# A change to a kernel

A Trainium2 kernel in raw Bass. Each change is traced through the code before it is run; then its result is given, and at the end why.

## The inputs

From the reference program:

~~~python
D_MODEL = 2048
BATCH = 1
SEQ = 512
DEPTH = 1
DEC_BATCH = 8
DEC_SEQ = 1
PAST_LEN = 4096
PAGE_SIZE = 128
N_GROUPS = 4
G_WIDTH = D_MODEL // N_GROUPS
A_CONV = 3
RET_HEADS = 4
RET_DK = G_WIDTH // RET_HEADS
RET_DV = G_WIDTH // RET_HEADS
RET_CHUNK = 128
ROPE_BASE = 10000.0
RWKV_HEAD = 64
RWKV_HEADS = G_WIDTH // RWKV_HEAD
W_LORA = 64
A_LORA = 64
G_LORA = 128
SHIFT_W = 3 * G_WIDTH + W_LORA + A_LORA + G_LORA
RWKV_GN_EPS = 64e-5
D_CONV = 31
N_MEM = 256
XA_HEADS = 4
XA_HD = D_MODEL // XA_HEADS
D_FF = 4 * D_MODEL
A_COLS = 3 * G_WIDTH
B_COLS = 4 * G_WIDTH
C_COLS = SHIFT_W
D_COLS = 2 * G_WIDTH
P_IN = A_COLS + B_COLS + C_COLS + D_COLS
EPS = 1e-6
kernel_name = 'hybrid_parallel_groups_decoder_step'
~~~

The reference program's inputs, by name, type and shape:

~~~text
x_prompt: float32 [1, 512, 2048]
x_sample: float32 [8, 1, 2048]
mem_prompt: float32 [1, 256, 2048]
state_conv_a: float32 [1, 8, 2, 512]
state_ret: float32 [1, 8, 4, 128, 128]
state_shift: float32 [1, 8, 1792]
state_wkv: float32 [1, 8, 8, 64, 64]
state_conv_d: float32 [1, 8, 30, 512]
cache_mem_k: float32 [1, 8, 256, 4, 512]
cache_mem_v: float32 [1, 8, 256, 4, 512]
g_mix: float32 [1, 2048]
w_in: float32 [1, 2048, 6400]
conv_a_w: float32 [1, 3, 512]
mu_c: float32 [1, 1792]
w0: float32 [1, 512]
w2: float32 [1, 64, 512]
a0: float32 [1, 512]
a2: float32 [1, 64, 512]
g2: float32 [1, 128, 512]
k_k: float32 [1, 512]
k_a: float32 [1, 512]
r_k: float32 [1, 512]
lnx_g: float32 [1, 512]
lnx_b: float32 [1, 512]
conv_d_w: float32 [1, 31, 512]
conv_d_b: float32 [1, 512]
ln_d_g: float32 [1, 512]
ln_d_b: float32 [1, 512]
w_out: float32 [1, 2048, 2048]
g_xa: float32 [1, 2048]
g_mem: float32 [1, 2048]
wq_x: float32 [1, 2048, 2048]
wk_x: float32 [1, 2048, 2048]
wv_x: float32 [1, 2048, 2048]
wo_x: float32 [1, 2048, 2048]
g_mlp: float32 [1, 2048]
w_up: float32 [1, 2048, 8192]
w_down: float32 [1, 8192, 2048]
g_final: float32 [2048]
~~~

## The kernel

This version passes the check below. Parts that the changes do not touch are left out, as marked.

~~~python
from contextlib import ExitStack
import numpy as np
import concourse.bass as bass
from concourse import mybir
F32 = mybir.dt.float32
F32R = mybir.dt.float32r
ACT = mybir.ActivationFunctionType
ALU = mybir.AluOpType
AX = mybir.AxisListType.X
P = 128
DM = 2048
KT = DM // P
NP = 512
NS = 8
T = NP + NS
H2 = T // 2
NM = 256
G = 512
GT = G // P
UK = 8
RING = 4
NA_T, NB_T, NC_T, ND_T = 12, 16, 14, 8
IN_T = NA_T + NB_T + NC_T + ND_T
C0, B0, D0, A0 = 0, NC_T, NC_T + NB_T, NC_T + NB_T + ND_T
FB = 8
FT = 4 * DM // P // FB
U_KV = 0
U_IN = U_KV + 2 * 2 * KT
U_OUT = U_IN + 2 * IN_T
U_Q = U_OUT + 2 * KT
U_O = U_Q + 2 * KT
U_MLP = U_O + 2 * KT
UNITS = U_MLP + FB * (2 * FT + KT)
CH = 64
LEVELS = 6
RC = 128
# ... lines 37 to 46 left out
PRM_W = _col
def constants():
# ... lines 49 to 54 left out
    blk = np.zeros((P, P), f)
# ... lines 56 to 90 left out
CST = {}
_col = 0
for _n, _a in constants().items():
    CST[_n] = (_col, _a.shape[1])
    _col += _a.shape[1]
CST_W = _col
W_COLS = 38400
# ... lines 98 to 101 left out
OFF_STG = OFF_SQ + 2 * T
OFF_MISC = OFF_STG + 2 * T
# ... lines 104 to 106 left out
class Lane:
    def __init__(self, eng, sem):
        self.eng, self.sem, self.n, self.base = eng, sem, 0, 0
    def done(self, ins):
        self.n += 1
        ins.then_inc(self.sem, 1)
        self.eng.wait_ge(self.sem, self.base + self.n)
    def tell(self, ins, sem, value):
        ins.then_inc(sem, 1)
        self.eng.wait_ge(sem, value)
def program(nc, A, O):
    ctx = ExitStack()
    with ctx:
        sems = {}
        def S(name):
            if name not in sems:
                sems[name] = ctx.enter_context(nc.semaphore(name))
            return sems[name]
        def at(kind, name):
            parts = ("mem", "x", "o", "m", "f") if kind in ("sq", "acc") else ("mem", "x", "y", "o", "a", "m")
            return parts.index(name) * (KT + (kind == "acc"))
        def sb(name, shape, dt=F32):
            return ctx.enter_context(nc.sbuf_tensor(name, shape, dt))
        raw = sb("raw", [P, RING, UK * P])
        hi = sb("hi", [P, RING, UK * P], F32R)
        lo = sb("lo", [P, RING, UK * P], F32R)
        prm = sb("prm", [P, PRM_W])
        ident, ones, swap, blk, eye2 = (sb(n, [P, CST[n][1]]) for n in ("ident", "ones", "swap", "blk", "eye2"))
        m_lt, m_le, m_lv, notfirst, epst = (sb(n, [P, CST[n][1]]) for n in ("m_lt", "m_le", "m_lv", "notfirst", "eps"))
        with nc.sbuf_tensor("work", [P, W_COLS], F32) as work:
            pass
# ... lines 138 to 145 stand in the diff
        def wk(off, *dims):
            n = int(np.prod(dims))
            v = work[:, off:off + n]
            if len(dims) == 2:
                v = v.rearrange("p (a b) -> p a b", a=dims[0])
            if len(dims) == 3:
                v = v.rearrange("p (a b c) -> p a b c", a=dims[0], b=dims[1])
            if len(dims) == 4:
                v = v.rearrange("p (a b c d) -> p a b c d", a=dims[0], b=dims[1], c=dims[2])
            return v
        def pr(name, j):
# ... lines 157 to 162 stand in the diff
        stg = wk(OFF_STG, 2, T)
        Y = wk(OFF_Y, KT, T)
        def halves(ap):
            return ap.rearrange("p (h t) -> p h t", h=2)
        def tile(ap, n):
            if isinstance(n, int):
                return ap[:, n, :]
            return ap[:, bass.ds(n, 1), :].rearrange("p a t -> p (a t)")
        def gphalf(par):
            return gp[:, par, :, 0:H2]
        raw_landed = [S(f"raw_landed{s}") for s in range(RING)]
        hi_ready, lo_ready, unit_done, evac = S("hi_ready"), S("lo_ready"), S("unit_done"), S("evac")
        two_halves = ((0, H2), (H2, T))
        def norm_pe(pe, tag, lhsT, src, sqt, joint):
            pe.wait_ge(S(tag + "_src"), 1)
            mean, var = (0, "_mean", src), (2, "_var", sqt)
            steps = [(j, *x) for x in (mean, var) for j in range(GT)] if joint else [(j, *x) for j in range(GT) for x in (mean, var)]
            for j, bank, sem, m in steps:
                if bank == 0 and not joint and j:
                    pe.wait_ge(S(tag + "_xc"), j)
                if bank == 2:
                    pe.wait_ge(S(tag + "_sq"), j + 1)
                    if not joint and j:
                        pe.wait_ge(S(tag + "_std"), j)
                for h, (c0, c1) in enumerate(two_halves):
                    last = nc.tensor.matmul(mp[:, bank + h, 0:H2], lhsT[:, :], m[:, j, c0:c1],
# ... lines 189 to 191 left out
        def norm_act(act, tag, src, sqt, n, eps, joint):
            for j in range(GT):
                act.wait_ge(S(tag + "_xc"), j + 1)
                nc.scalar.activation(sqt[:, j, :], src[:, j, :], ACT.Square).then_inc(S(tag + "_sq"), 1)
                if not joint:
                    act.wait_ge(S(tag + "_var"), j + 1)
                    nc.scalar.activation(halves(sqt[:, j, :]), mp[:, 2:4, 0:H2], ACT.Sqrt, scale=1.0 / n,
                                         bias=epst[:, eps:eps + 1]).then_inc(S(tag + "_std"), 1)
            if joint:
                act.wait_ge(S(tag + "_var"), 1)
                nc.scalar.activation(halves(sqt[:, 0, :]), mp[:, 2:4, 0:H2], ACT.Sqrt, scale=1.0 / n,
                                     bias=epst[:, eps:eps + 1]).then_inc(S(tag + "_std"), 1)
        def norm_dve(dve, lane, tag, src, sqt, n, joint):
            for j in range(GT):
                dve.wait_ge(S(tag + "_mean"), 1 if joint else j + 1)
                nc.vector.scalar_tensor_tensor(out=halves(src[:, j, :]), in0=mp[:, 0:2, 0:H2], scalar=-1.0 / n,
                                               in1=halves(src[:, j, :]), op0=ALU.mult, op1=ALU.add).then_inc(S(tag + "_xc"), 1)
# ... lines 209 to 227 left out
        def d_act(act, lane):
            act.dma_start(d_in, pt[:, D0:D0 + ND_T, :]).then_inc(S("d_loaded"), 16)
            for j in range(GT):
                act.dma_start(d_us[:, j, :, 0:TAPS - 1], A["st_d"][:, j, :, :]).then_inc(S("d_loaded"), 16)
# ... lines 232 to 234 left out
            act.dma_start(O["conv_d_p"], d_up[:, :, NP:NP + TAPS - 1]).then_inc(S("mix_stored"), 16)
            for j in range(GT):
                act.dma_start(O["conv_d_s"][:, j, :, :], d_us[:, j, :, 1:TAPS]).then_inc(S("mix_stored"), 16)
# ... lines 238 to 240 left out
        def d_dve(dve, lane):
# ... lines 242 to 249 left out
            for k in range(TAPS):
                for j in range(GT):
                    x, c = d_up[:, j, k:k + NP], d_c[:, j, 0:NP]
                    w = prm[:, w0 + j * TAPS + k:w0 + j * TAPS + k + 1]
                    if k == 0:
                        ins = nc.vector.tensor_scalar(c, x, w, pr("conv_d_b", j), ALU.mult, ALU.add)
                    else:
                        dve.wait_ge(lane.sem, first + (k - 1) * GT + j + 1)
                        ins = nc.vector.scalar_tensor_tensor(out=c, in0=x, scalar=w, in1=c, op0=ALU.mult, op1=ALU.add)
                    ins.then_inc(lane.sem, 1)
                    lane.n += 1
            for j in range(GT):
                w = prm[:, w0 + j * TAPS:w0 + (j + 1) * TAPS]
                for b in range(NS):
                    ins = nc.vector.tensor_tensor(d_w[:, j, b, :], d_us[:, j, b, :], w, ALU.mult)
                    ins.then_inc(lane.sem, 1)
# ... lines 266 to 268 left out
            for j in range(GT):
                ins = nc.vector.tensor_scalar(d_c[:, j, NP:], d_c[:, j, NP:], pr("conv_d_b", j), None, ALU.add)
# ... lines 271 to 274 left out
            for j in range(GT):
                ins = nc.vector.tensor_scalar(d_c[:, j, :], d_c[:, j, :], pr("ln_d_g", j), pr("ln_d_b", j), ALU.mult, ALU.add)
# ... lines 277 to 284 left out
        def a_act(act, lane):
            act.dma_start(a_in, pt[:, A0:A0 + NA_T, :]).then_inc(S("a_loaded"), 16)
            act.dma_start(a_us[:, :, 0:2, :], A["st_a"]).then_inc(S("a_loaded"), 16)
            act.wait_ge(S("a_u"), 3)
            act.dma_start(O["conv_a_p"], a_up[:, :, NP:NP + 2]).then_inc(S("mix_stored"), 16)
            act.dma_start(O["conv_a_s"], a_us[:, :, 1:3, :]).then_inc(S("mix_stored"), 16)
# ... lines 291 to 323 left out
        def b_act(act, lane):
# ... lines 325 to 328 left out
            for n, t in (("cos", b_cos), ("sin", b_sin), ("dmat", wk(9360, 512)), ("qdec", wk(9872, 512)),
                         ("kdec", wk(10384, 512)), ("sel", wk(10896, 1024))):
                c, w = CST[n]
                act.dma_start(t, A["consts"][:, c:c + w]).then_inc(S("b_loaded"), 16)
            act.wait_ge(S("b_rotated"), 1)
            act.dma_start(b_st, A["st_ret"]).then_inc(S("b_st_loaded"), 16)
            act.wait_ge(S("b_st_loaded"), 16)
            for h in range(GT):
                nc.scalar.activation(b_st[:, :, h, :], b_st[:, :, h, :], ACT.Copy, scale=gam[h]).then_inc(S("b_st_dec"), 1)
            act.wait_ge(S("b_s_final"), 1)
            act.dma_start(O["ret_p"], b_s).then_inc(S("mix_stored"), 16)
            act.wait_ge(S("b_st_new"), NS * GT)
            act.dma_start(O["ret_s"], b_st).then_inc(S("mix_stored"), 16)
# ... lines 342 to 401 left out
        def b_dve(dve, lane):
            dve.wait_ge(S("b_loaded"), 16 * 7)
            for j in range(2 * GT):
                dve.wait_ge(S("b_swapped"), j + 1)
                nc.vector.tensor_tensor(halves(b_rot[:, j, :]), mp[:, (j % 2) * 2:(j % 2) * 2 + 2, 0:H2], halves(b_sin), ALU.mult).then_inc(S("b_sw"), 1)
# ... lines 407 to 412 left out
            for c in range(nchunk):
                cs = slice(c * RC, (c + 1) * RC)
                ins = nc.vector.tensor_tensor(b_qd[:, :, cs], b_q[:, :, cs], b_qdec, ALU.mult)
# ... lines 416 to 426 left out
            for c in range(nchunk):
                dve.wait_ge(S("b_kv"), c + 1)
                for h in range(GT):
                    if c == 0:
                        ins = nc.vector.tensor_copy(b_s[:, h, :], mp[:, 2, h * P:(h + 1) * P])
                    else:
                        ins = nc.vector.scalar_tensor_tensor(out=b_s[:, h, :], in0=b_s[:, h, :], scalar=gam[h] ** RC,
# ... lines 434 to 442 left out
            for b in range(NS):
                dve.wait_ge(S("b_vb"), b + 1)
                for h in range(GT):
                    nc.vector.scalar_tensor_tensor(out=b_st[:, b, h, :], in0=mp[:, 2 + b % 2, h * P:(h + 1) * P],
                                                   scalar=b_k[:, h, NP + b:NP + b + 1], in1=b_st[:, b, h, :],
                                                   op0=ALU.mult, op1=ALU.add).then_inc(S("b_st_new"), 1)
# ... lines 449 to 612 left out
        def c_dve(dve, lane):
# ... lines 614 to 670 left out
            for i in range(0, NP // CH):
                ts = bass.ds(i * CH, CH)
                dve.wait_ge(S("c_g"), i * 3 + 3)
                for x, a, g in ((x_kk, c_kk, g_ex), (x_b, c_a, g_iv), (x_k, c_k, g_iv), (x_v, c_v, None)):
                    for h in range(2):
                        ps, cs_ = slice(64 * h, 64 * h + 64), slice(CH * h, CH * h + CH)
                        if g is None:
                            ins = V.tensor_copy(x[ps, :, cs_], a[ps, :, ts])
                        else:
                            ins = V.tensor_tensor(x[ps, :, cs_], a[ps, :, ts], g[ps, :, :], ALU.mult)
                        ins.then_inc(S("c_x"), 1)
# ... lines 682 to 695 left out
                V.tensor_tensor(x_Al, x_A, over(m_lv[:, 0:P], GT, P), ALU.mult).then_inc(S("c_A0"), 1)
                dve.wait_ge(S("c_A0"), i + 1)
                V.tensor_tensor(x_MT, eye4, x_Al, ALU.subtract).then_inc(S("c_M"), 1)
# ... lines 699 to 702 left out
                V.tensor_tensor(x_M, eye4, bank(0, GT, P), ALU.subtract).then_inc(S("c_M"), 1)
                per = 2 * LEVELS - 1
                dve.wait_ge(S("c_M"), i * per + 1)
                for l in range(1, LEVELS):
                    V.tensor_tensor(x_Al, x_A, over(m_lv[:, l * P:(l + 1) * P], GT, P), ALU.mult).then_inc(S("c_Al"), 1)
                    dve.wait_ge(S("c_M"), i * per + 2 * l)
                    if l < LEVELS - 1:
                        dve.wait_ge(S("c_Z"), i * (per - 2) + (2 * l))
                        V.tensor_tensor(x_M, x_M, bank(1, GT, P), ALU.subtract).then_inc(S("c_M"), 1)
                    else:
                        dve.wait_ge(S("c_Z"), i * (per - 2) + (2 * l - 1))
                    V.tensor_tensor(x_MT, x_MT, bank(2, GT, P), ALU.subtract).then_inc(S("c_M"), 1)
# ... lines 715 to 717 left out
                for p in range(GT):
                    V.scalar_tensor_tensor(out=x_F[:, p, :], in0=ident[:, :], scalar=g_in[:, p, CH - 1:CH], in1=mp[:, 2, p * P:(p + 1) * P],
                                           op0=ALU.mult, op1=ALU.subtract).then_inc(S("c_Fc"), 1)
                dve.wait_ge(S("c_R"), i + 1)
                V.tensor_tensor(r_e, r_d, bank(0, GT, CH), ALU.subtract).then_inc(S("c_Re"), 1)
# ... lines 723 to 726 left out
                V.tensor_tensor(c_S, bank(2, GT, P), x_H, ALU.add).then_inc(S("c_state"), 1)
# ... lines 728 to 743 left out
        def act_mix(act, lane):
            act.wait_ge(S("stored0"), 16 * (2 * KT + IN_T) // 2 + 16)
            act.wait_ge(S("stored1"), 16 * (2 * KT + IN_T) // 2 + 16)
# ... lines 747 to 775 left out
        def act_attn(act, lane):
            act.wait_ge(unit_done, U_O)
            act.wait_ge(evac, 2 * KT + IN_T + 2 * KT + 2)
            act.dma_start(v_t, O["mem_v"]).then_inc(S("kv_loaded"), 16)
            act.dma_start(k_t, O["mem_k"]).then_inc(S("kv_loaded"), 16)
            for h in range(4):
                act.wait_ge(S("t_bias"), h + 1)
                for t in range(NP // P):
                    nc.scalar.activation(p_r[:, t, :], mp[:, t // 2, (t % 2) * NM:(t % 2 + 1) * NM], ACT.Exp, scale=XA_SCALE,
                                         bias=p_m[:, 1, t:t + 1], accum_out=p_m[:, 2, t:t + 1]).then_inc(S("t_exp"), 1)
            act.wait_ge(S("v_nat"), 8)
            for n in range(2 * NS):
                if n >= 2:
                    act.wait_ge(S("cache_used"), n - 1)
                act.dma_start(s_kv[n % 2], A["cache_k" if n < NS else "cache_v"][n % NS]).then_inc(S(f"cache_loaded{n % 2}"), 16)
# ... lines 791 to 794 left out
        def pe_attn(pe):
# ... lines 796 to 804 left out
            pe.wait_ge(evac, 2 * KT + IN_T + 2 * KT + 2)
# ... lines 806 to 856 left out
        def dve_attn(dve, lane):
# ... lines 858 to 876 left out
            lane.done(V.tensor_reduce(s_m[0:32, 0:1], mp[0:32, 2, 0:NM], AX, ALU.max))
            lane.tell(V.tensor_scalar(s_m[0:32, 1:2], s_m[0:32, 0:1], -XA_SCALE, None, ALU.mult), S("s_bias"), 1)
            dve.wait_ge(S("s_exp"), 1)
            lane.done(V.reciprocal(s_m[0:32, 2:3], s_m[0:32, 2:3]))
# ... lines 881 to 888 left out
        def _(sp):
            def load(w, n, u, s):
                sp.wait_ge(hi_ready, u - (RING - 1))
                sp.wait_ge(lo_ready, u - (RING - 1))
                sp.dma_start(raw[:, s, :], w[bass.ds(n, 1)].rearrange("a p n -> (a p) n")).then_inc(raw_landed[s], 16)
            for s in range(RING):
                sp.dma_start(raw[:, s, :], A["w_k"][s]).then_inc(raw_landed[s], 16)
            for name, u0, first in (("w_k", U_KV, 1), ("w_v", U_KV + 2 * KT, 0), ("w_in", U_IN, 0), ("w_out", U_OUT, 0),
                                    ("w_q", U_Q, 0), ("w_o", U_O, 0)):
                for i in range(first, A[name].shape[0] // RING):
                    for s in range(RING):
                        load(A[name], i * RING + s, i * RING + (u0 + s), s)
            for f in range(0, FB):
                u = f * (2 * FT + KT)
                for i in range(0, 2 * FT // RING):
                    for s in range(RING):
                        load(A["w_up"], f * (2 * FT) + i * RING + s, u + i * RING + (U_MLP + s), s)
                for i in range(0, KT // RING):
                    for s in range(RING):
                        load(A["w_down"], f * KT + i * RING + s, u + i * RING + (U_MLP + 2 * FT + s), s)
        @block.gpsimd
        def _(pool):
            for i in range(0, UNITS // RING):
                for s in range(RING):
                    pool.wait_ge(hi_ready, i * RING + (s + 1))
# ... lines 914 to 978 stand in the diff
            lane = Lane(act, S("act_lane"))
            def split(i, ubase, s):
                act.wait_ge(raw_landed[s], i * 16 + 16 * (ubase // RING + 1))
                if not (isinstance(i, int) and ubase + RING * i < RING):
                    act.wait_ge(unit_done, i * RING + (ubase + s - (RING - 1)))
                nc.scalar.activation(hi[:, s, :], raw[:, s, :], ACT.Copy).then_inc(hi_ready, 1)
            def squares_and_hi(name, src, n, g, do_sq=True):
                for k in range(KT):
                    if k >= 2 and do_sq:
                        act.wait_ge(S("acc"), k + at("acc", name))
                    if do_sq:
# ... lines 990 to 1015 stand in the diff
                        split(i, u0 + RING, 2 * s)
# ... lines 1017 to 1065 stand in the diff
            per = 2 * FT + KT
            def mlp_block(f, peel):
                for j in range(FT // 2):
                    for s in range(2):
                        for q in range(2):
                            split(f * (per // RING) + (j + 1), U_MLP, 2 * s + q)
                        act.wait_ge(evac, f * (FT + KT) + (t0 + 2 * j + s + 3))
                        act.wait_ge(S("ul"), f * FT + (2 * j + s + 1))
                        nc.scalar.activation(usq[:, s, :], hid[:, s, :], ACT.Square).then_inc(S("usq"), 1)
                        act.wait_ge(S("usq"), f * FT + (2 * j + s + 1))
                        nc.scalar.activation(uh[:, 2 * j + s, :], usq[:, s, :], ACT.Copy).then_inc(S("uh"), 1)
                for j in range(KT // 4):
                    if peel and j == KT // 4 - 1:
                        break
                    for s in range(RING):
                        split(f * (per // RING) + (FT // 2 + j + 1), U_MLP, s)
            for f in range(0, FB - 1):
# ... lines 1083 to 1097 stand in the diff
        def _(dve):
            lane = Lane(dve, S("dve_lane"))
            nc.vector.memset(stg[:, 0, 0:1], 0.0).then_inc(evac, 2)
            nc.vector.memset(stg[:, 0, 1:2], 0.0).then_inc(S("stored0"), 16)
            nc.vector.memset(stg[:, 1, 0:1], 0.0).then_inc(S("stored1"), 16)
# ... lines 1103 to 1109 stand in the diff
                nc.vector.tensor_tensor(acc[:, 0:n], acc[:, 0:n], sq[:, k % 2, 0:n], ALU.add).then_inc(S("acc"), 1)
            def lows(name, src, n, g, do_sq=True):
                if do_sq:
                    nc.vector.memset(acc[:, 0:n], 0.0).then_inc(S("acc"), 1)
                for k in range(KT):
                    dve.wait_ge(S("xh"), (k + 1) + at("xh", name))
                    if g:
                        nc.vector.scalar_tensor_tensor(out=xl[:, k, 0:n], in0=src(k), scalar=pr(g, k), in1=xh[:, k, 0:n].bitcast(F32),
                                                       op0=ALU.mult, op1=ALU.subtract).then_inc(S("xl"), 1)
                    else:
# ... lines 1120 to 1176 stand in the diff
            per = 2 * FT + KT
            nc.vector.memset(stg[:, 0, 0:1], 0.0).then_inc(S("ul"), 2)
            dve.wait_ge(S("ul"), 2)
            for f in range(0, FB):
                for j in range(FT // 2):
                    for s in range(2):
                        n = 2 * j + s
                        dve.wait_ge(unit_done, f * per + (U_MLP + 4 * j + 2 * s + 2))
                        nc.vector.scalar_tensor_tensor(out=halves(hid[:, s, :]), in0=gphalf(s), scalar=0.0, in1=halves(rstd[:, :]),
# ... lines 1186 to 1201 stand in the diff
_COLS = {"A": (0, 1536), "B": (1536, 3584), "C": (3584, 5376), "D": (5376, 6400)}
def _tiles(a):
    a = np.asarray(a)
    a = a.reshape(a.shape[:-1] + (a.shape[-1] // P, P))
    return np.moveaxis(np.moveaxis(a, -1, 0), -1, 1)
def _untile(a):
    a = np.moveaxis(np.moveaxis(a, 1, -1), 0, -1)
    return a.reshape(a.shape[:-2] + (-1,))
def _units(w, k_tiles):
    k, n = w.shape
    u = w.reshape(k_tiles // UK, UK, P, n // P, P).transpose(3, 0, 2, 1, 4)
    return u.reshape(-1, P, UK * P)
def _layout(i):
    c = np.ascontiguousarray
    w_in = np.concatenate([i["w_in"][0][:, _COLS[g][0]:_COLS[g][1]] for g in "CBDA"], 1)
    prm = {n: i[n][0] for n in ("g_mix", "g_xa", "g_mem", "g_mlp", "mu_c", "w0", "a0", "k_k", "k_a", "r_k", "lnx_g",
                                "lnx_b", "conv_a_w", "conv_d_b", "ln_d_g", "ln_d_b")}
    prm = {n: _tiles(a).reshape(P, -1) if a.ndim == 1 else a.reshape(-1, GT, P).transpose(2, 0, 1).reshape(P, -1)
           for n, a in prm.items()}
    prm["g_final"] = _tiles(i["g_final"])
    prm["conv_d_w"] = i["conv_d_w"][0].reshape(TAPS, GT, P).transpose(2, 1, 0).reshape(P, -1)
    x = np.concatenate([i["x_prompt"][0], i["x_sample"][:, 0]], 0)
    return {
        "w_k": c(_units(i["wk_x"][0], KT)), "w_v": c(_units(i["wv_x"][0], KT)), "w_in": c(_units(w_in, KT)),
        "w_out": c(_units(i["w_out"][0], KT)), "w_q": c(_units(i["wq_x"][0], KT)), "w_o": c(_units(i["wo_x"][0], KT)),
        "w_up": c(_units(i["w_up"][0], KT)),
        "w_down": np.concatenate([_units(i["w_down"][0][f * FT * P:(f + 1) * FT * P], FT) for f in range(FB)], 0),
        "params": c(np.concatenate([prm[n] for n in PRM], 1)),
        "consts": np.concatenate(list(constants().values()), 1),
        "x_t": c(_tiles(x)),
        "mem_t": c(_tiles(i["mem_prompt"][0])),
# ... lines 1233 to 1239 left out
        "cache_k": c(i["cache_mem_k"][0].reshape(NS, NM, KT, P).transpose(0, 3, 2, 1).reshape(NS, P, -1)),
# ... lines 1241 to 1256 left out
    y = _untile(o["y_t"])
# ... lines 1258 to 1270 left out
~~~

## The check

Each version is built for the chip and then run in the instruction-level simulator with its race detector on. The run must end, and the outputs must be finite and agree with the reference within bounds. A version can fail by a data race, a semaphore race, a deadlock, NaN or inf, wrong values, a read of memory that it has not written, or a refusal by the build. The simulator fills memory that was never written with NaN and refuses most reads of bytes that still belong to an earlier tile. The race detector takes semaphore waits and drains, with what follows from them, as order. Queue order serves between TensorE's matmuls and transposes, except in the row-tile case below; on another engine it does not order a compute instruction's write after an earlier compute instruction's read, whatever the distance. It also counts as data races, when nothing orders them, two engines on one PSUM bank and 32-partition quadrant, reads included; two matmuls from different row tiles of one tiling mode into one bank and quadrant; and two Pool instructions in which different Q7 cores both read or both write the same 16 partitions, the cores being counted from each operand's start partition. A wait on an engine's compute instruction covers its earlier compute instructions. Most reads of SBUF or PSUM bytes last written under another tensor's name are refused, padding included.

## Change 1, to the kernel above

~~~diff
--- before.py
+++ after.py
@@ -138,8 +138,11 @@
         xh = sb("xh", [P, KT, T], F32R)
         xl = sb("xl", [P, KT, T], F32R)
         sb("between", [P, OFF_Y - 2 * KT * T])
-        uh = sb("uh", [P, FT, T], F32R)
-        ul = sb("ul", [P, FT, T], F32R)
+        with nc.sbuf_tensor("uh", [P, FT, T], F32R) as uh, nc.sbuf_tensor("ul", [P, FT, T], F32R) as ul:
+            pass
+        mh = sb("mh", [P, KT, NM], F32R)
+        ml = sb("ml", [P, KT, NM], F32R)
+        sb("after", [P, 2 * FT * T - 2 * KT * NM])
         gp = ctx.enter_context(nc.psum_tensor("gp", [P, 2, 2, 512], F32))
         mp = ctx.enter_context(nc.psum_tensor("mp", [P, 4, 512], F32))
         pt = nc.dram_tensor("proj_scratch", [P, IN_T, T], F32, kind="Internal").ap()
@@ -157,6 +160,8 @@
             c = PRM[name][0] + j
             return prm[:, c:c + 1]
         X = wk(OFF_X, KT, T)
+        Mm = wk(0, KT, NM)
+        rstdx = wk(OFF_MISC, T)
         acc = wk(OFF_ACC, T)
         rstd = wk(OFF_RSTD, T)
         sq = wk(OFF_SQ, 2, T)
@@ -914,65 +919,70 @@
                     nc.gpsimd.tensor_tensor(lo[:, s, :], raw[:, s, :], hi[:, s, :].bitcast(F32), ALU.subtract).then_inc(lo_ready, 1)
         @block.tensor
         def _(pe):
-            def product(t, par, units, u, moving, cols, split=None):
+            def product(t, par, units, u, moving, cols, ready=None, base=0):
                 pe.wait_ge(evac, t + 1)
                 last_unit = len(units) - 1
                 for q, (s, k0) in enumerate(units):
                     pe.wait_ge(lo_ready, u + (q + 1))
-                    if split and q == 1:
-                        pe.wait_ge(S("xl"), split)
                     for kt in range(UK):
+                        if ready is not None:
+                            pe.wait_ge(ready, base + k0 + kt + 1)
                         wh = hi[:, s, kt * P:(kt + 1) * P]
                         wl = lo[:, s, kt * P:(kt + 1) * P]
-                        mh, ml = moving(k0 + kt)
-                        for w, m, a, b in ((wh, mh, kt == 0 and q == 0, False), (wh, ml, False, False),
-                                           (wl, mh, False, kt == UK - 1 and q == last_unit)):
+                        xhi, xlo = moving(k0 + kt)
+                        for w, m, a, b in ((wh, xhi, kt == 0 and q == 0, False), (wh, xlo, False, False),
+                                           (wl, xhi, False, kt == UK - 1 and q == last_unit)):
                             for h, (c0, c1) in enumerate(cols):
                                 last = nc.tensor.matmul(gp[:, par, h, 0:c1 - c0], w, m[:, c0:c1], start=a, stop=b)
                     last.then_inc(unit_done, 1)
             def x_moving(k):
                 return xh[:, k, :], xl[:, k, :]
+            def m_moving(k):
+                return mh[:, k, :], ml[:, k, :]
             def u_moving(k):
                 return uh[:, k, :], ul[:, k, :]
             two = ((0, H2), (H2, T))
-            def gemm(name, tiles, t0, u0, cols=two):
-                split = at("xl", name) + KT
-                pe.wait_ge(S("xl"), split - KT + UK)
-                for i in range(0, tiles // 2):
-                    for s in range(2):
-                        product(i * 2 + (t0 + s), s, ((2 * s, 0), (2 * s + 1, UK)), i * 4 + (u0 + 2 * s), x_moving, cols, split)
+            def gemm_tile(name, n, t0, u0, moving=x_moving, cols=two):
+                product(n + t0, n % 2, ((2 * (n % 2), 0), (2 * (n % 2) + 1, UK)), 2 * n + u0, moving, cols,
+                        S("xl") if n == 0 else None, at("xl", name))
             def sum_squares(name, n, cols):
                 pe.wait_ge(S("acc"), n + at("acc", name))
                 for h, (c0, c1) in enumerate(cols):
                     last = nc.tensor.matmul(mp[:, h, 0:c1 - c0], ones[:, :], acc[:, c0:c1], start=True, stop=True)
                 return last
             mem = ((0, NM),)
-            pe.wait_ge(S("const_loaded"), 16 * 11)
-            sum_squares("mem", KT + 1, mem).then_inc(S("ss"), 1)
-            gemm("mem", 2 * KT, 0, U_KV, mem)
-            sum_squares("x", KT + 1, two).then_inc(S("ss"), 1)
-            gemm("x", IN_T, 2 * KT, U_IN)
+            pe.wait_ge(S("norm_consts"), 48)
+            for n in range(2 * KT):
+                gemm_tile("mem", n, 0, U_KV, m_moving, mem)
+                if n == 1:
+                    sum_squares("mem", KT + 1, mem).then_inc(S("ss"), 1)
+                if n == KT + 4:
+                    sum_squares("x", KT + 1, two).then_inc(S("ss"), 1)
+            pe.wait_ge(S("const_loaded"), 16 * 8)
+            for n in range(IN_T):
+                gemm_tile("x", n, 2 * KT, U_IN)
             pe_mix(pe)
             t0 = 2 * KT + IN_T
-            gemm("y", KT, t0, U_OUT)
-            sum_squares("o", KT + 1, two).then_inc(S("ss"), 1)
-            gemm("o", KT, t0 + KT, U_Q)
+            for n in range(KT):
+                gemm_tile("y", n, t0, U_OUT)
+            for n in range(KT):
+                gemm_tile("o", n, t0 + KT, U_Q)
+                if n == 0:
+                    sum_squares("o", KT + 1, two).then_inc(S("ss"), 1)
             pe_attn(pe)
-            gemm("a", KT, t0 + 2 * KT, U_O)
-            sum_squares("m", KT + 1, two).then_inc(S("ss"), 1)
-            pe.wait_ge(S("xl"), KT + at("xl", "m"))
+            for n in range(KT):
+                gemm_tile("a", n, t0 + 2 * KT, U_O)
             t0 += 3 * KT
             for f in range(0, FB):
-                for j in range(FT // 2):
-                    for s in range(2):
-                        product(f * (FT + KT) + (t0 + 2 * j + s), s, ((2 * s, 0), (2 * s + 1, UK)),
-                                f * (2 * FT + KT) + (U_MLP + 4 * j + 2 * s), x_moving, two)
-                for j in range(0, KT // 4):
-                    for s in range(4):
-                        if s == 0:
-                            pe.wait_ge(S("ul"), f * FT + (FT + 2))
-                        product(f * (FT + KT) + j * 4 + (t0 + FT + s), s % 2, ((s, 0),),
-                                f * (2 * FT + KT) + j * 4 + (U_MLP + 2 * FT + s), u_moving, two)
+                for n in range(FT):
+                    s = n % 2
+                    product(f * (FT + KT) + (t0 + n), s, ((2 * s, 0), (2 * s + 1, UK)), f * (2 * FT + KT) + (U_MLP + 2 * n),
+                            x_moving, two, S("xl") if f == 0 and n == 0 else None, at("xl", "m"))
+                    if f == 0 and n == 0:
+                        sum_squares("m", KT + 1, two).then_inc(S("ss"), 1)
+                for n in range(KT):
+                    product(f * (FT + KT) + (t0 + FT + n), n % 2, ((n % 4, 0),), f * (2 * FT + KT) + (U_MLP + 2 * FT + n),
+                            u_moving, two, S("ul") if n == 0 else None, f * FT + 2)
             sum_squares("f", KT + 1, two).then_inc(S("ss"), 1)
         @block.scalar
         def _(act):
@@ -990,26 +1000,38 @@
                         nc.scalar.activation(sq[:, k % 2, 0:n], src(k), ACT.Square).then_inc(S("sq"), 1)
                     sc = pr(g, k) if g else 1.0
                     nc.scalar.activation(xh[:, k, 0:n], src(k), ACT.Copy, scale=sc).then_inc(S("xh"), 1)
-            def root(k, n, mean, cols):
+            def root(k, n, mean, cols, to):
                 act.wait_ge(S("ss"), k)
                 for h, (c0, c1) in enumerate(cols):
-                    ins = nc.scalar.activation(rstd[:, c0:c1], mp[:, h, 0:c1 - c0], ACT.Sqrt, scale=1.0 / mean, bias=epst[:, 0:1])
+                    ins = nc.scalar.activation(to[:, c0:c1], mp[:, h, 0:c1 - c0], ACT.Sqrt, scale=1.0 / mean, bias=epst[:, 0:1])
                     if h < len(cols) - 1:
                         lane.done(ins)
                 lane.tell(ins, S("root"), k)
             two = ((0, H2), (H2, T))
-            for n, t in (("ident", ident), ("ones", ones), ("swap", swap), ("blk", blk), ("eye2", eye2), ("m_lt", m_lt),
-                         ("m_le", m_le), ("m_lv", m_lv), ("notfirst", notfirst), ("eps", epst)):
+            for n, t in (("ones", ones), ("eps", epst)):
+                c, w = CST[n]
+                act.dma_start(t[:, :], A["consts"][:, c:c + w]).then_inc(S("norm_consts"), 16)
+            act.dma_start(prm[:, :], A["params"]).then_inc(S("norm_consts"), 16)
+            for c in range(4):
+                act.dma_start(Mm[:, 4 * c:4 * c + 4, :], A["mem_t"][:, 4 * c:4 * c + 4, :]).then_inc(S(f"mem_loaded{c}"), 16)
+            for n, t in (("ident", ident), ("swap", swap), ("blk", blk), ("eye2", eye2), ("m_lt", m_lt),
+                         ("m_le", m_le), ("m_lv", m_lv), ("notfirst", notfirst)):
                 c, w = CST[n]
                 act.dma_start(t[:, :], A["consts"][:, c:c + w]).then_inc(S("const_loaded"), 16)
-            act.dma_start(prm[:, :], A["params"]).then_inc(S("const_loaded"), 16)
-            act.dma_start(X[:, :, 0:NM], A["mem_t"]).then_inc(S("mem_loaded"), 16)
-            act.wait_ge(S("const_loaded"), 16 * 11)
-            act.wait_ge(S("mem_loaded"), 16)
-            squares_and_hi("mem", lambda k: X[:, k, 0:NM], NM, "g_mem")
-            for s in range(RING):
-                split(0, 0, s)
-            root(1, NM, DM, ((0, NM),))
+            for c in range(4):
+                act.dma_start(X[:, 4 * c:4 * c + 4, :], A["x_t"][:, 4 * c:4 * c + 4, :]).then_inc(S(f"x_loaded{c}"), 16)
+            act.wait_ge(S("norm_consts"), 48)
+            for k in range(KT):
+                if k % 4 == 0:
+                    act.wait_ge(S(f"mem_loaded{k // 4}"), 16)
+                nc.scalar.activation(mh[:, k, :], Mm[:, k, :], ACT.Copy, scale=pr("g_mem", k)).then_inc(S("xh"), 1)
+                if k % 4 == 1:
+                    split(0, 0, k // 4)
+            for k in range(KT):
+                if k >= 2:
+                    act.wait_ge(S("acc"), k + at("acc", "mem"))
+                nc.scalar.activation(sq[:, k % 2, 0:NM], Mm[:, k, :], ACT.Square).then_inc(S("sq"), 1)
+            root(1, NM, DM, ((0, NM),), rstd)
             def store_loop(tiles, t0, u0, dst, n, sem):
                 for i in range(0, tiles // 2):
                     for s in range(2):
@@ -1017,49 +1039,52 @@
                         split(i, u0 + RING, 2 * s + 1)
                         act.wait_ge(evac, i * 2 + (t0 + s + 3))
                         act.dma_start(dst(i * 2 + s), stg[:, s, 0:n]).then_inc(S(f"{sem}{s}"), 16)
-            store_loop(KT, 0, U_KV, lambda n: O["mem_k"][:, bass.ds(n, 1), :].rearrange("p a t -> p (a t)"), NM, "stored")
-            for i in range(0, KT // 2):
-                for s in range(2):
-                    split(i, U_KV + 2 * KT + RING, 2 * s)
-                    split(i, U_KV + 2 * KT + RING, 2 * s + 1)
-                    act.wait_ge(evac, i * 2 + (KT + s + 3))
-                    act.dma_start(O["mem_v"][:, bass.ds(i * 2 + s, 1), :].rearrange("p a t -> p (a t)"),
-                                  stg[:, s, 0:NM]).then_inc(S(f"stored{s}"), 16)
-            act.wait_ge(unit_done, U_IN)
-            act.wait_ge(S("xl"), KT + at("xl", "mem"))
-            act.dma_start(X, A["x_t"]).then_inc(S("x_loaded"), 16)
-            act.wait_ge(S("x_loaded"), 16)
-            squares_and_hi("x", lambda k: X[:, k, :], T, "g_mix")
-            root(2, T, DM, two)
+            for n in range(2 * KT):
+                split(n // 2, U_KV + RING, 2 * (n % 2))
+                split(n // 2, U_KV + RING, 2 * (n % 2) + 1)
+                if n == KT + 6:
+                    root(2, T, DM, two, rstdx)
+                act.wait_ge(evac, n + 3)
+                act.dma_start(O["mem_k" if n < KT else "mem_v"][:, n % KT, :], stg[:, n % 2, 0:NM]).then_inc(S(f"stored{n % 2}"), 16)
+                if n < KT:
+                    if n == 0:
+                        act.wait_ge(S("xl"), KT)
+                    if n % 4 == 0:
+                        act.wait_ge(S(f"x_loaded{n // 4}"), 16)
+                    nc.scalar.activation(xh[:, n, :], X[:, n, :], ACT.Copy, scale=pr("g_mix", n)).then_inc(S("xh"), 1)
+                    if n >= 2:
+                        act.wait_ge(S("acc"), n + at("acc", "x"))
+                    nc.scalar.activation(sq[:, n % 2, :], X[:, n, :], ACT.Square).then_inc(S("sq"), 1)
             store_loop(IN_T, 2 * KT, U_IN, lambda n: pt[:, bass.ds(n, 1), :].rearrange("p a t -> p (a t)"), T, "stored")
             act_mix(act, lane)
-            act.dma_start(X, A["x_t"]).then_inc(S("x_loaded"), 16)
+            act.dma_start(X, A["x_t"]).then_inc(S("x_again"), 16)
             squares_and_hi("y", lambda k: Y[:, k, :], T, None, do_sq=False)
-            def residual_loop(tiles, t0, u0, name):
-                for i in range(0, tiles // 2):
-                    for s in range(2):
-                        split(i, u0 + RING, 2 * s)
-                        split(i, u0 + RING, 2 * s + 1)
-                        act.wait_ge(evac, i * 2 + (t0 + s + 3))
-                        act.wait_ge(S("acc"), (i * 2 + (s + 1)) + at("acc", name))
-                        nc.scalar.activation(sq[:, s, :], tile(X, i * 2 + s), ACT.Square).then_inc(S("sq"), 1)
+            def hi_of_x(k, g):
+                nc.scalar.activation(xh[:, k, :], X[:, k, :], ACT.Copy, scale=pr(g, k)).then_inc(S("xh"), 1)
+            def residual(t0, u0, name, g, after):
+                for n in range(KT):
+                    split(n // 2, u0 + RING, 2 * (n % 2))
+                    split(n // 2, u0 + RING, 2 * (n % 2) + 1)
+                    if n == KT - 1:
+                        act.wait_ge(unit_done, after)
+                        hi_of_x(0, g)
+                        hi_of_x(1, g)
+                    act.wait_ge(evac, n + (t0 + 3))
+                    act.wait_ge(S("acc"), n + 1 + at("acc", name))
+                    nc.scalar.activation(sq[:, n % 2, :], X[:, n, :], ACT.Square).then_inc(S("sq"), 1)
+                for k in range(2, KT):
+                    hi_of_x(k, g)
             t0 = 2 * KT + IN_T
-            residual_loop(KT, t0, U_OUT, "o")
-            def rescale(name):
-                act.wait_ge(S("acc"), (KT + 1) + at("acc", name[0]))
-                act.wait_ge(unit_done, name[2])
-                for k in range(KT):
-                    nc.scalar.activation(xh[:, k, :], X[:, k, :], ACT.Copy, scale=pr(name[1], k)).then_inc(S("xh"), 1)
-                root(name[3], T, DM, two)
-            rescale(("o", "g_xa", U_Q, 3))
+            residual(t0, U_OUT, "o", "g_xa", U_Q)
+            root(3, T, DM, two, rstd)
             for i in range(0, KT // 2):
                 for s in range(RING):
                     split(i, U_Q + RING, s)
             act_attn(act, lane)
             act.wait_ge(S("attn_done"), 1)
             squares_and_hi("a", lambda k: Y[:, k, :], T, None, do_sq=False)
-            residual_loop(KT, t0 + 2 * KT, U_O, "m")
-            rescale(("m", "g_mlp", U_MLP, 4))
+            residual(t0 + 2 * KT, U_O, "m", "g_mlp", U_MLP)
+            root(4, T, DM, two, rstd)
             t0 += 3 * KT
             hid = wk(OFF_MISC, 2, T)
             usq = wk(OFF_SQ, 2, T)
@@ -1083,15 +1108,15 @@
                 mlp_block(f, False)
             mlp_block(FB - 1, True)
             for k in range(KT):
-                if k == 0:
-                    act.wait_ge(evac, t0 + FB * (FT + KT) + 2)
+                act.wait_ge(evac, t0 + (FB - 1) * (FT + KT) + FT + k + 3)
                 if k >= 2:
                     act.wait_ge(S("acc"), k + at("acc", "f"))
                 nc.scalar.activation(sq[:, k % 2, :], X[:, k, :], ACT.Square).then_inc(S("sq"), 1)
-            root(5, T, DM, two)
-            act.wait_ge(S("y_final"), KT)
-            act.dma_start(O["y_t"], X).then_inc(S("y_stored"), 16)
-            act.wait_ge(S("y_stored"), 16)
+            root(5, T, DM, two, rstd)
+            for c in range(4):
+                act.wait_ge(S("y_final"), 4 * c + 4)
+                act.dma_start(O["y_t"][:, 4 * c:4 * c + 4, :], X[:, 4 * c:4 * c + 4, :]).then_inc(S("y_stored"), 16)
+            act.wait_ge(S("y_stored"), 64)
             act.wait_ge(S("stored0"), 16 * (2 * KT + IN_T) // 2 + 16)
             act.wait_ge(S("stored1"), 16 * (2 * KT + IN_T) // 2 + 16)
         @block.vector
@@ -1103,7 +1128,7 @@
             dve.wait_ge(evac, 2)
             dve.wait_ge(S("stored0"), 16)
             dve.wait_ge(S("stored1"), 16)
-            dve.wait_ge(S("const_loaded"), 16 * 11)
+            dve.wait_ge(S("norm_consts"), 48)
             def accumulate(name, k, n):
                 dve.wait_ge(S("sq"), (k + 1) + at("sq", name))
                 dve.wait_ge(S("acc"), (k + 1) + at("acc", name))
@@ -1120,57 +1145,68 @@
                         nc.vector.tensor_tensor(xl[:, k, 0:n], src(k), xh[:, k, 0:n].bitcast(F32), ALU.subtract).then_inc(S("xl"), 1)
                     if do_sq:
                         accumulate(name, k, n)
-            def invert(k, n):
+            def invert(k, n, r):
                 dve.wait_ge(S("root"), k)
-                lane.done(nc.vector.reciprocal(rstd[:, 0:n], rstd[:, 0:n]))
-            def stage_loop(tiles, t0, u0, n):
-                for i in range(0, tiles // 2):
-                    for s in range(2):
-                        dve.wait_ge(unit_done, i * 4 + (u0 + 2 * s + 2))
-                        dve.wait_ge(S(f"stored{s}"), i * 16 + (16 * t0 // 2 + 16))
-                        if n == NM:
-                            nc.vector.tensor_tensor(stg[:, s, 0:n], gp[:, s, 0, 0:n], rstd[:, 0:n], ALU.mult).then_inc(evac, 1)
-                        else:
-                            nc.vector.tensor_tensor(halves(stg[:, s, :]), gphalf(s), halves(rstd[:, :]), ALU.mult).then_inc(evac, 1)
-            dve.wait_ge(S("mem_loaded"), 16)
-            lows("mem", lambda k: X[:, k, 0:NM], NM, "g_mem")
-            invert(1, NM)
-            stage_loop(2 * KT, 0, U_KV, NM)
-            dve.wait_ge(S("x_loaded"), 16)
-            lows("x", lambda k: X[:, k, :], T, "g_mix")
-            invert(2, T)
-            stage_loop(IN_T, 2 * KT, U_IN, T)
+                lane.done(nc.vector.reciprocal(r[:, 0:n], r[:, 0:n]))
+            def stage_tile(n, t0, u0, cols, scale):
+                s = n % 2
+                dve.wait_ge(unit_done, 2 * n + u0 + 2)
+                dve.wait_ge(S(f"stored{s}"), 16 * ((n + t0) // 2 + 1))
+                if cols == NM:
+                    nc.vector.tensor_tensor(stg[:, s, 0:NM], gp[:, s, 0, 0:NM], scale[:, 0:NM], ALU.mult).then_inc(evac, 1)
+                else:
+                    nc.vector.tensor_tensor(halves(stg[:, s, :]), gphalf(s), halves(scale[:, :]), ALU.mult).then_inc(evac, 1)
+            nc.vector.memset(acc[:, 0:NM], 0.0).then_inc(S("acc"), 1)
+            for k in range(KT):
+                dve.wait_ge(S("xh"), k + 1)
+                nc.vector.scalar_tensor_tensor(out=ml[:, k, :], in0=Mm[:, k, :], scalar=pr("g_mem", k), in1=mh[:, k, :].bitcast(F32),
+                                               op0=ALU.mult, op1=ALU.subtract).then_inc(S("xl"), 1)
+            for k in range(KT):
+                accumulate("mem", k, NM)
+            invert(1, NM, rstd)
+            nc.vector.memset(acc[:, :], 0.0).then_inc(S("acc"), 1)
+            for n in range(2 * KT):
+                if n == KT + 6:
+                    invert(2, T, rstdx)
+                stage_tile(n, 0, U_KV, NM, rstd)
+                if n < KT:
+                    dve.wait_ge(S("xh"), n + 1 + at("xh", "x"))
+                    nc.vector.scalar_tensor_tensor(out=xl[:, n, :], in0=X[:, n, :], scalar=pr("g_mix", n), in1=xh[:, n, :].bitcast(F32),
+                                                   op0=ALU.mult, op1=ALU.subtract).then_inc(S("xl"), 1)
+                    accumulate("x", n, T)
+            dve.wait_ge(S("const_loaded"), 16 * 8)
+            for n in range(IN_T):
+                stage_tile(n, 2 * KT, U_IN, T, rstdx)
             dve_mix(dve, lane)
             lows("y", lambda k: Y[:, k, :], T, None, do_sq=False)
-            dve.wait_ge(S("x_loaded"), 32)
-            def residual_loop(tiles, t0, u0, name):
+            dve.wait_ge(S("x_again"), 16)
+            def low_of_x(name, k, g):
+                dve.wait_ge(S("xh"), (k + 1) + at("xh", name))
+                nc.vector.scalar_tensor_tensor(out=xl[:, k, :], in0=X[:, k, :], scalar=pr(g, k), in1=xh[:, k, :].bitcast(F32),
+                                               op0=ALU.mult, op1=ALU.subtract).then_inc(S("xl"), 1)
+            def residual(u0, name, g):
                 nc.vector.memset(acc[:, :], 0.0).then_inc(S("acc"), 1)
-                for i in range(0, tiles // 2):
-                    for s in range(2):
-                        dve.wait_ge(unit_done, i * 4 + (u0 + 2 * s + 2))
-                        x = halves(tile(X, i * 2 + s))
-                        nc.vector.tensor_tensor(x, gphalf(s), x, ALU.add).then_inc(evac, 1)
-                        dve.wait_ge(S("sq"), (i * 2 + (s + 1)) + at("sq", name))
-                        dve.wait_ge(S("acc"), (i * 2 + (s + 1)) + at("acc", name))
-                        nc.vector.tensor_tensor(acc[:, :], acc[:, :], sq[:, s, :], ALU.add).then_inc(S("acc"), 1)
-            def lows_of_x(name, g):
-                for k in range(KT):
-                    dve.wait_ge(S("xh"), (k + 1) + at("xh", name))
-                    nc.vector.scalar_tensor_tensor(out=xl[:, k, :], in0=X[:, k, :], scalar=pr(g, k), in1=xh[:, k, :].bitcast(F32),
-                                                   op0=ALU.mult, op1=ALU.subtract).then_inc(S("xl"), 1)
+                for n in range(KT):
+                    dve.wait_ge(unit_done, 2 * n + (u0 + 2))
+                    x = halves(X[:, n, :])
+                    nc.vector.tensor_tensor(x, gphalf(n % 2), x, ALU.add).then_inc(evac, 1)
+                    if n == KT - 1:
+                        low_of_x(name, 0, g)
+                        low_of_x(name, 1, g)
+                    accumulate(name, n, T)
+                for k in range(2, KT):
+                    low_of_x(name, k, g)
             t0 = 2 * KT + IN_T
-            residual_loop(KT, t0, U_OUT, "o")
-            lows_of_x("o", "g_xa")
-            invert(3, T)
+            residual(U_OUT, "o", "g_xa")
+            invert(3, T, rstd)
             for i in range(0, KT // 2):
                 for s in range(2):
                     dve.wait_ge(unit_done, i * 4 + (U_Q + 2 * s + 2))
                     nc.vector.tensor_tensor(halves(tile(Y, i * 2 + s)), gphalf(s), halves(rstd[:, :]), ALU.mult).then_inc(evac, 1)
             dve_attn(dve, lane)
             lows("a", lambda k: Y[:, k, :], T, None, do_sq=False)
-            residual_loop(KT, t0 + 2 * KT, U_O, "m")
-            lows_of_x("m", "g_mlp")
-            invert(4, T)
+            residual(U_O, "m", "g_mlp")
+            invert(4, T, rstd)
             t0 += 3 * KT
             hid = wk(OFF_MISC, 2, T)
             usq = wk(OFF_SQ, 2, T)
@@ -1186,16 +1222,16 @@
                                                        op0=ALU.max, op1=ALU.mult).then_inc(evac, 1)
                         dve.wait_ge(S("uh"), f * FT + (n + 1))
                         nc.vector.tensor_tensor(ul[:, n, :], usq[:, s, :], uh[:, n, :].bitcast(F32), ALU.subtract).then_inc(S("ul"), 1)
-                for j in range(0, KT // 4):
-                    for s in range(4):
-                        dve.wait_ge(unit_done, f * per + j * 4 + (U_MLP + 2 * FT + s + 1))
-                        x = halves(tile(X, j * 4 + s))
-                        nc.vector.tensor_tensor(x, gphalf(s % 2), x, ALU.add).then_inc(evac, 1)
-            dve.wait_ge(evac, t0 + FB * (FT + KT) + 2)
-            nc.vector.memset(acc[:, :], 0.0).then_inc(S("acc"), 1)
-            for k in range(KT):
-                accumulate("f", k, T)
-            invert(5, T)
+                if f == FB - 1:
+                    nc.vector.memset(acc[:, :], 0.0).then_inc(S("acc"), 1)
+                for n in range(KT):
+                    dve.wait_ge(unit_done, f * per + n + (U_MLP + 2 * FT + 1))
+                    x = halves(X[:, n, :])
+                    nc.vector.tensor_tensor(x, gphalf(n % 2), x, ALU.add).then_inc(evac, 1)
+                    if f == FB - 1 and n:
+                        accumulate("f", n - 1, T)
+            accumulate("f", KT - 1, T)
+            invert(5, T, rstd)
             for k in range(KT):
                 nc.vector.scalar_tensor_tensor(out=X[:, k, :], in0=X[:, k, :], scalar=pr("g_final", k), in1=rstd[:, :],
                                                op0=ALU.mult, op1=ALU.mult).then_inc(S("y_final"), 1)
~~~

### Trace

1. Inventory, in diff order.
 - Allocation: `uh`/`ul` released, and `mh`, `ml` (4096 columns each) plus `after` laid over them. New views `Mm` (work 0..4095) and `rstdx` (OFF_MISC).
 - PE: `product` takes `ready`/`base` for per-k waits on `xl` or `ul`. `gemm` becomes `gemm_tile`. The `sum_squares` calls move after some products (mp banks 0, 1; `ss`). MLP loops are flattened.
 - ACT head: `norm_consts`, `mem_loaded0..3`, `const_loaded` (8 DMAs), `x_loaded0..3`. The mem pass writes `mh`, then `sq`.
 - ACT KV loop: also does x's `xh`, `sq` and `root(2)`. `residual` replaces `residual_loop` and `rescale`.
 - ACT tail: per-tile `evac` wait before each final square, and `y_t` stored in four DMAs.
 - DVE: `stage_tile`, x lows and accumulation inside the KV loop, `residual`, and `accumulate("f", n - 1, T)` inside the last down-projection loop.

2. Memory. `uh`+`ul` held 2*8*520 = 8320 columns. `mh`+`ml`+`after` = 4096+4096+128 = 8320, so the layout closes. `Mm` shares bytes with `xh`. Does `xh[:, 0, :]` overwrite `Mm` too early? ACT first waits `S("xl"), KT`, so all 16 DVE reads of `Mm` are over. ACT's own square reads are behind `root(1)`: sq, then acc 17, then ss 1. Both readers are ordered. PE reads `mh`, `ml` under the names ACT and DVE wrote, with `xl` k+1 awaited per k.

3. Mem start. `evac` starts at 2, so products 0 and 1 pass waits 1 and 2. Units 0..3 are split at k = 1, 5, 9, 13 without needing PE. `sum_squares("mem")` waits acc 17 = memset 1 + 16. DVE then inverts, and memset takes acc to 18 = at("acc","x") 17 + 1. The memset is behind PE's read of `acc` through root 1.

4. KV loop. At n=0, ACT splits units 4 and 5 after unit_done 1 and 2, then waits evac 3 from stage 0. At n=15, DVE accumulates to acc 34, and PE after n=20 waits 17+17 = 34. At n=22, ACT's splits need unit_done 45 and 46. Product 22 needs evac 23, which stage 20 supplies, so `root(2)` runs and DVE's `invert(2)` gets past. At n=31, stage waits `stored1` 16*(15+1) = 256, which the store of n=29 completes. No cycle here.
 - `rstdx` is written by the root before DVE reads it, and `hid` reuses its place only in the MLP.

5. Consts. Eight names remain under `const_loaded`; PE and DVE wait 128. `ones`, `eps` and `prm` are under `norm_consts`, awaited at 48 by ACT, PE and DVE. Counts agree, and every wait is for the full total.

6. Residual "o". Could `hi_of_x(0)` overwrite `xh` under PE? ACT waits unit_done U_Q, the end of product y 15. DVE adds X 15 and signals evac before `low_of_x`, then accumulates 15. ACT issues the two highs before its own evac wait, and acc 16+34 = 50 follows accumulate 14. Both sides progress. PE's o product 0 uses units U_Q, U_Q+1 split at n=14, and acc 51 is reached before ss 3. Residual "m" has the same counts shifted to 51, with its sum placed after MLP product 0, whose evac need t0+1 is already met.

7. Last down-projection, f=7. Let E be evac before down tile 0: E = t0+2+7*24+8 = t0+178. DVE's loop:
 - n=0: add X 0, evac E+1.
 - n=1: add X 1, evac E+2, then `accumulate("f", n - 1, T)` with n-1 = 0, which waits `sq` >= 1 + at("sq","f") = 65. The four earlier parts gave 64 (`usq` is another semaphore).
 Who supplies sq 65? Only ACT's final k loop, placed after `mlp_block(FB - 1, True)`.

8. Can ACT leave that block? Its tail runs `split(f * (per // RING) + (FT // 2 + j + 1), U_MLP, s)` for j = 0, 1, 2; the peel breaks at j=3. per = 32, so i = 56+5+j, and the wait is unit_done >= 4i + U_MLP + s - 3 = U_MLP + 224 + 17 + 4j + s.
 - j=0, s=0..3: needs down tiles 0..3 finished.
 - j=1, s=0: needs unit_done U_MLP+224+21, which is down tile 4 finished.
 - j=2, s=3: needs down tile 11 finished.

9. Can PE finish down tile 4 while DVE stands at n=1? `product` waits `evac, t + 1` with t = 168+t0+8+n.
 - Tile 2: t0+179 = E+1, given by DVE's n=0.
 - Tile 3: t0+180 = E+2, given by n=1.
 - Tile 4: t0+181 = E+3, given only by DVE's n=2.
 DVE does not reach n=2 before `accumulate("f", 0)` completes. PE therefore stops before tile 4, with unit_done at U_MLP+244 where ACT needs U_MLP+245.

10. Does any other source break the ring? `evac` is incremented only by DVE in this phase. The square of k=0 itself needs just evac t0+168+8+3 = E+1, already met, but ACT's instruction stream is in order and stands at the split of the next ring slot. Each engine runs its own stream and meets others only through semaphores, so no reordering rescues it. The removed code had DVE add all 16 tiles first and accumulate afterwards, which kept this ring open.

11. Later lines: the four `y_t` DMAs wait `y_final` 4, 8, 12, 16 and `y_stored` 64, which add up, but are never reached.

12. Weighing. The new overlays, the moved sums and the KV interleave each close on a counted wait. The ring in steps 7 to 9 is certain on every schedule: DVE at sq 65, ACT at the split wait for down tile 4, PE at evac E+3. The forecast is that the run stops in the last feed-forward block with the three engines waiting on each other.

Verdict before the run: it deadlocks (chance of passing: 3 in 100).

### Result

The version deadlocked.

~~~text
DeadlockException: Deadlock detected!
simulate(): machine quiescent with 14 timeline(s) still parked — deadlock:
  Core 0: ACT waits for PE, PE waits for DVE, DVE waits for ACT.
  Core 0: ACT is stuck at I-31927 (Activation, kernel.py:994): unit_done (Sem106) is 504 and must be >= 505. PE I-28682 (Matmult, kernel.py:936) would add 1, but comes 48 instructions after I-28634, where PE is stuck; 11 more instructions would add to it.
  Core 0: PE is stuck at I-28634 (EventSemaphore, just before kernel.py:936): evac (Sem107) is 310 and must be >= 311. DVE I-34776
~~~

## Trying a fix

Steps 7 to 9 found it: `unit_done` 504 is U_MLP+244, needing 505; `evac` 310 is E+2, needing 311. The DVE line is cut. ACT's last split needs down tile 11, hence DVE's add 9 first. A nine-tile lag supplies this and keeps some overlap.

~~~diff
--- before.py
+++ after.py
@@ -1229,7 +1229,8 @@
                     x = halves(X[:, n, :])
                     nc.vector.tensor_tensor(x, gphalf(n % 2), x, ALU.add).then_inc(evac, 1)
-                    if f == FB - 1 and n:
-                        accumulate("f", n - 1, T)
-            accumulate("f", KT - 1, T)
+                    if f == FB - 1 and n >= 9:
+                        accumulate("f", n - 9, T)
+            for k in range(KT - 9, KT):
+                accumulate("f", k, T)
             invert(5, T, rstd)
             for k in range(KT):
~~~

Add 9 raises `evac` to E+10, which admits down tile 11, so ACT can finish its splits and supply `sq` 65. The loop accumulates tiles 0 to 6 and the tail 7 to 15: still sixteen, and `acc` ends at 85. Squares reuse `sq` only behind the matching `acc` count. The remaining risk is a race hidden by the deadlock, in the final sums or the final stores; the printed counts show none. Chance of passing: 88 in 100.

The patched version passed the check.

The run confirms that the nine-tile lag opens the ring and that no race or wrong value lay behind it; the patched version was not run on a chip. The patch cures the fault. It gives up part of the overlap: seven sums stay in the last down-projection loop instead of fifteen. Issuing ACT's final squares between the splits of `mlp_block` is another place to mend.

## Why change 1 failed

The deciding rule is that each stream runs in order, so an increment that lies behind an unmet wait cannot serve a wait elsewhere, and three such waits closed a ring. Before the change, DVE waited for no final `sq` until it had added all 16 down tiles, so PE's `evac` waits and ACT's splits never depended on a final square. A chip would hang too (not run); the Trainium skill's page on debugging hangs names unsatisfiable semaphore waits as a cause.

The trace in hindsight. The forecast of the deadlock was right, by the real cause. Steps 7 to 9 decided it, and they hold. The first result settles that the run got past the mem, KV and residual phases of steps 2 to 6. The pass of the patched version agrees in the simulator with those closings and with the `y_t` counts of step 11. The trace named no second fault, and none showed once the ring was open.

To carry over. When a wait on another engine's product moves into a loop that also releases waits on other engines, check whether the producer must first pass waits that depend on later trips of that loop. Compare the counts at the first trip where the slack, here two PSUM halves and four ring slots, is used up.
